# A change to a kernel

A Trainium2 kernel in Tile. Each change is traced through the code before it is run; then its result is given, and at the end why.

## The inputs

From the reference program:

~~~python
D_MODEL = 1024
BATCH = 1
SEQ = 4096
DEPTH = 2
DEC_BATCH = 8
DEC_SEQ = 16
PAST_LEN = 2048
CHUNK = 64
N_A_LAYERS = DEPTH // 2
N_B_LAYERS = DEPTH - N_A_LAYERS
D_RNN = D_MODEL
N_RG_BLOCKS = 4
RG_BLOCK = D_RNN // N_RG_BLOCKS
CONV_WIDTH = 4
RG_C = 8.0
N_HEADS = 16
HEAD_DIM = 64
N_KV_HEADS = 2
GROUP = N_HEADS // N_KV_HEADS
WINDOW = 128
WIN_CHUNKS = WINDOW // CHUNK
EPS = 1e-6
kernel_name = "yoco_rglru_swa_sink_stream_step"
_drawn_inputs = setup_inputs
def setup_inputs(seed: int = 0) -> dict:
    key = jax.random.key(seed)
    ks = iter(jax.random.split(key, 32))
    nrm = lambda shape, scale: jax.random.normal(next(ks), shape, jnp.float32) * scale
    f32 = jnp.float32
    kv_len = min(WINDOW, PAST_LEN)
    u = jax.random.uniform(next(ks), (N_A_LAYERS, D_RNN), f32, 0.9, 0.999)
    a_base = u ** (1.0 / RG_C)
    a_lambda = jnp.log(a_base) - jnp.log1p(-a_base)
    return {
        "x_prompt": nrm((BATCH, SEQ, D_MODEL), 1.0),
        "x_sample": nrm((DEC_BATCH, DEC_SEQ, D_MODEL), 1.0),
        "cache_k": nrm((DEC_BATCH, kv_len, N_KV_HEADS, HEAD_DIM), 1.0),
        "cache_v": nrm((DEC_BATCH, kv_len, N_KV_HEADS, HEAD_DIM), 1.0),
        "state_conv": nrm((N_A_LAYERS, DEC_BATCH, CONV_WIDTH - 1, D_RNN), 1.0),
        "state_rglru": nrm((N_A_LAYERS, DEC_BATCH, D_RNN), 0.5),
        "a_norm": 1.0 + nrm((N_A_LAYERS, D_MODEL), 0.02),
        "a_w_in": nrm((N_A_LAYERS, D_MODEL, 2 * D_RNN), D_MODEL ** -0.5),
        "a_conv_w": nrm((N_A_LAYERS, CONV_WIDTH, D_RNN), CONV_WIDTH ** -0.5),
        "a_conv_b": nrm((N_A_LAYERS, D_RNN), 0.02),
        "a_gate_a_w": nrm((N_A_LAYERS, N_RG_BLOCKS, RG_BLOCK, RG_BLOCK), RG_BLOCK ** -0.5),
        "a_gate_a_b": nrm((N_A_LAYERS, D_RNN), 0.02),
        "a_gate_x_w": nrm((N_A_LAYERS, N_RG_BLOCKS, RG_BLOCK, RG_BLOCK), RG_BLOCK ** -0.5),
        "a_gate_x_b": nrm((N_A_LAYERS, D_RNN), 0.02),
        "a_lambda": a_lambda,
        "a_w_out": nrm((N_A_LAYERS, D_RNN, D_MODEL), D_RNN ** -0.5),
        "kv_norm": 1.0 + nrm((D_MODEL,), 0.02),
        "w_kv": nrm((D_MODEL, 2 * N_KV_HEADS * HEAD_DIM), D_MODEL ** -0.5),
        "k_norm": 1.0 + nrm((HEAD_DIM,), 0.02),
        "b_norm": 1.0 + nrm((N_B_LAYERS, D_MODEL), 0.02),
        "b_w_in": nrm((N_B_LAYERS, D_MODEL, 2 * N_HEADS * HEAD_DIM), D_MODEL ** -0.5),
        "q_norm": 1.0 + nrm((N_B_LAYERS, HEAD_DIM), 0.02),
        "sinks": nrm((N_B_LAYERS, N_HEADS), 0.5),
        "b_w_out": nrm((N_B_LAYERS, N_HEADS * HEAD_DIM, D_MODEL), (N_HEADS * HEAD_DIM) ** -0.5),
    }
def setup_inputs(seed=0):
    import zlib
    import numpy as np
    out = dict(_drawn_inputs(seed))
    spreads = {}
    factors = {'a_norm': 2.806,
     'a_gate_a_b': 8.0,
     'a_gate_x_b': 7.769,
     'kv_norm': 2.813,
     'k_norm': 2.894,
     'b_norm': 8.0,
     'q_norm': 8.0,
     'sinks': 34.256}
    for name, (base, spread) in spreads.items():
        noise = np.random.default_rng([zlib.crc32(name.encode()), seed]).standard_normal(out[name].shape)
        drawn = base * np.exp(spread * noise) if base else spread * noise
        out[name] = __import__('jax').numpy.asarray(drawn.astype(out[name].dtype))
    for name, factor in factors.items():
        out[name] = (out[name] * factor).astype(out[name].dtype)
    return out
~~~

## The kernel

This version passes the check below. Parts that the changes do not touch are left out, as marked.

~~~python
from contextlib import ExitStack
import concourse.bass as bass
import concourse.tile as tile
from concourse import mybir
from concourse.masks import make_identity
from concourse._compat import with_exitstack
F16 = mybir.dt.float16
BF16 = mybir.dt.bfloat16
F32 = mybir.dt.float32
U32 = mybir.dt.uint32
I32 = mybir.dt.int32
AF = mybir.ActivationFunctionType
OP = mybir.AluOpType
AX = mybir.AxisListType.X
PSUM = bass.MemoryType.PSUM
DRAM = bass.MemoryType.DRAM
P = 128
KT = 8
NB = 256
NS = 128
EPS = 1e-6
# ... lines 22 to 26 left out
    def col(self):
        self.ncol = getattr(self, "ncol", 0) + 1
        return self.cols[:, self.ncol - 1:self.ncol]
# ... lines 30 to 37 left out
    nc.vector.tensor_scalar(p.bitcast(U32), p.bitcast(U32), 0x7F800000, None, op0=OP.bitwise_and)
    return p
def rsqrt(e, v, scale, eps, tag):
    nc = e.nc
    w = list(v.shape)
    x = e.sm.tile(w, F32, name="rx" + tag)
    y = e.sm.tile(w, F32, name="ry" + tag)
    t = e.sm.tile(w, F32, name="rt" + tag)
    if isinstance(eps, float):
        nc.vector.tensor_scalar(x, v, scale, eps, op0=OP.mult, op1=OP.add)
    else:
        nc.vector.scalar_tensor_tensor(x, v, scale, eps, op0=OP.mult, op1=OP.add)
    nc.vector.tensor_scalar(t.bitcast(U32), x.bitcast(U32), 1, None, op0=OP.logical_shift_right)
    nc.vector.tensor_scalar(y.bitcast(I32), t.bitcast(I32), -1.0, float(0x5F3759DF), op0=OP.mult, op1=OP.add)
    nc.vector.tensor_scalar(x, x, -0.5, None, op0=OP.mult)
    for _ in range(3):
        nc.vector.tensor_tensor(t, y, y, op=OP.mult)
        nc.vector.tensor_tensor(t, t, x, op=OP.mult)
        nc.vector.scalar_tensor_tensor(y, t, 1.5, y, op0=OP.add, op1=OP.mult)
    return y
def absmax_rows(e, mx, fac, tag):
    m1 = e.sm.tile([P, 1], F32, name="m1" + tag)
    e.nc.vector.tensor_tensor_reduce(mx, mx, fac, scale=1.0, scalar=2.0 ** -100, op0=OP.mult, op1=OP.max, accum_out=m1)
    return m1
def absmax_all(e, m1, tag):
    nc = e.nc
    ps = e.ps_s.tile([P, 512], F32, name="pss")[:, :P]
    nc.tensor.matmul(ps, m1.to_broadcast([P, P]), e.ident, start=True, stop=True)
    m2 = e.sm.tile([P, 1], F32, name="m2" + tag)
    nc.vector.tensor_reduce(m2, ps, axis=AX, op=OP.max)
# ... lines 68 to 71 left out
    nc.vector.tensor_scalar(m.bitcast(U32), m.bitcast(U32), 0x7F800000, None, op0=OP.bitwise_and)
    s = e.sm.tile([P, 1], F32, name="is" + tag)
    nc.vector.tensor_scalar(s.bitcast(I32), m.bitcast(I32), -1.0, float((2 * 127 + 6 + up) << 23), op0=OP.mult, op1=OP.add)
    return s, m
class Prep:
    def __init__(self, e, w, src, ranges, ends, pool, act=()):
# ... lines 78 to 82 left out
        self.raw = [w[:, k + 2] for k in range(n_in)]
# ... lines 84 to 86 left out
        self.src = src[:, n_in:]
        self.mx = e.sm.tile([P, len(ranges)], F32, name=f"mx{len(ranges)}", bufs=2 if len(ranges) < 8 else 3)
# ... lines 89 to 93 left out
        for i, (k, c0, c1) in enumerate(self.ranges):
            if k in pieces and k in self.act:
                junk = e.tmp.tile([P, 512], BF16, name="junk", bufs=1)[:, :c1 - c0]
# ... lines 97 to 115 left out
    def finish(self):
        e, nc, w = self.e, self.e.nc, self.w
        wid = w.shape[2]
        s_, si = e.col(), e.col()
# ... lines 120 to 125 left out
        for i, (k, c0, c1) in enumerate(self.ranges[self.pool:], self.pool):
            r = self.raw[k][:, c0:c1]
            nc.gpsimd.tensor_tensor(r, r, gs[:, i:i + 1].to_broadcast([P, c1 - c0]), op=OP.mult)
        for i, (k, c0, c1) in enumerate(self.ranges):
            f, r = w[:, k].bitcast(F16), self.raw[k][:, c0:c1]
            hi, lo = f[:, c0:c1], f[:, wid + c0:wid + c1]
# ... lines 132 to 138 left out
def part(w, k, a, c0, c1):
    n = w.shape[-1]
    return w[:, k].bitcast(F16)[:, a * n + c0:a * n + c1]
def prep_slot(e, slot, src, fac, facabs, ends, wid=512, pool=6, act=()):
# ... lines 143 to 201 stand in the diff
        pass
def weave(gens, sides):
    i = 0
    for f in sides.get(0, ()):
        f()
    for g in gens:
        for _ in g:
            i += 1
            for f in sides.get(i, ()):
                f()
    return i
def dyn_scale(e, mx, tag):
    nc = e.nc
    with e.tc.high_priority():
        s, p = inv_scale(e, absmax_rows(e, mx, e.one8[:, 0:mx.shape[1]], tag), 13, tag)
    si = e.sm.tile([P, 1], F32, name="di" + tag)
    nc.vector.tensor_scalar(si, p, 2.0 ** -13 / XS, None, op0=OP.mult)
    return s, si
# ... lines 220 to 226 stand in the diff
    nc.scalar.activation(t, t, AF.Exp, scale=-1.0)
    nc.vector.tensor_scalar(z, t, 2.0, None, op0=OP.add)
# ... lines 229 to 233 left out
        nc.vector.tensor_tensor(acc, acc, z2, op=OP.mult)
        nc.vector.tensor_scalar(acc, acc, 1.0 / d, None, op0=OP.add)
    nc.vector.tensor_tensor(acc, acc, z, op=OP.mult)
# ... lines 237 to 250 left out
    e.sstate = e.keep.tile([P, NB], F32, name="sstate")
# ... lines 252 to 265 left out
        setattr(e, nm, e.keep.tile([P, w, KT], F32, name=nm))
# ... lines 267 to 292 left out
    work = e.sm.tile([P, 20], F32, name="pairw")
# ... lines 294 to 317 left out
def a_pair_gates(e, p):
    nc = e.nc
    _, gi = e.prep[p][1].finish()
# ... lines 321 to 325 left out
    e.wO = [prep_slot(e, 5 + o, e.ins["a_w_out"][o], e.one8, e.one8, ends[:, 2 * o:2 * o + 2], act=(0,)[o:]) for o in range(2)]
def a_out_finish(e):
    e.soi = [w.finish()[1] for w in e.wO]
    e.wO = [w.w for w in e.wO]
class BlockA:
    def __init__(self, e, bi):
        self.e, self.bi = e, bi
# ... lines 333 to 381 stand in the diff
        W = e.wA[p]
        ps = e.ps_m.tile([P, 2, NB], F32, name="pm")[:, :, :n]
        for t in range(2):
# ... lines 385 to 397 stand in the diff
            self.hg = [hg[:, 2 * q:2 * q + 2] for q in range(4)]
        js = slice(2 * p, 2 * p + 2)
        px = self.proj(p, 0, mid)
        if self.sample:
# ... lines 402 to 427 left out
        self.st[p] = [xc, xhl]
    def silu(self, p):
        e, n, nc = self.e, self.n, self.e.nc
        pg = self.proj(p, 1)
# ... lines 432 to 435 left out
    def gates(self, p):
# ... lines 437 to 439 left out
        pr = e.ps_g.tile([P, 2, NB], F32, name="pg")[:, :, :n]
        pi = e.ps_g.tile([P, 2, NB], F32, name="pg")[:, :, :n]
        for w_, ps in enumerate((pr, pi)):
            for t in range(2):
                run(mm3(e, ps[:, t], lambda k, a: part(e.gW[p // 2][:, p % 2], w_, a, 256 * k + t * P, 256 * k + t * P + P), lambda k, b: xhl[:, b, k], range(2)))
        tr = e.tmp.tile([P, 2, NB], F32, name="tr", bufs=1)[:, :, :n]
# ... lines 446 to 455 left out
        nc.vector.scalar_tensor_tensor(th, tr, 1.0, th, op0=OP.add, op1=OP.mult)
# ... lines 457 to 478 left out
        hg = self.hg[p]
        for t in range(2):
            j = 2 * p + t
            nc.vector.scalar_tensor_tensor(hg[:, t], h[:, t], e.chg[:, 0, j:j + 1], v[:, t], op0=OP.mult, op1=OP.mult)
        e.anchor = nc.vector.tensor_reduce(self.mx[:, p:p + 1], hg, axis=mybir.AxisListType.XY, op=OP.max,
                                           apply_absolute_value=True), act
    def split(self):
# ... lines 486 to 499 stand in the diff
            nc.scalar.activation(hi, src, AF.Copy, scale=s)
            nc.vector.scalar_tensor_tensor(lo, src, s, hi, op0=OP.mult, op1=OP.subtract)
# ... lines 502 to 543 stand in the diff
        a_pair_gload(e, 1)
    a_pair_gin(e, 0)
    for p in range(4):
        bs.conv(p)
# ... lines 548 to 577 left out
    prev = b0
    wb = b_weights(e)
    for i in range(1, e.nblk):
        b = blocks[i]
        nxt = blocks[i + 1] if i + 1 < e.nblk else None
        first, last = i == 1, nxt is None
# ... lines 584 to 593 left out
        b.silu(0)
        if last:
# ... lines 596 to 603 stand in the diff
        b.silu(1)
        step()
# ... lines 606 to 617 stand in the diff
        if first:
            a_out_finish(e)
        if last:
            e.wG.append(b_fetch(e, "g0", 2))
        b.gates(1)
        step()
        if last:
            e.wKV = b_fetch(e, "kv", "4a")
# ... lines 626 to 652 stand in the diff
                e.store(e.outs["p_conv"], e.hist)
            b.silu(3)
            step()
# ... lines 656 to 688 stand in the diff
def b_eps(e, s, cols):
    nc = e.nc
    t = e.sm.tile([P, 1], F32, name="epst")
    nc.vector.tensor_scalar(t, s, XS, None, op0=OP.mult)
    nc.vector.tensor_tensor(t, t, t, op=OP.mult)
    nc.vector.tensor_scalar(t, t, EPS, None, op0=OP.mult)
    nc.vector.tensor_copy(cols, t.to_broadcast(list(cols.shape)))
def b_group(e, name, src, fac, facabs):
    nc = e.nc
    wid = src.shape[2]
    dst = e.dram.tile([P, KT, wid], F32, name=name)
    def piece(k):
        t = e.tmp.tile([P, 512], F32, name="bw")[:, :wid]
        e.load(t, src[:, k])
        return t
    mx = e.sm.tile([P, KT], F32, name="mx8", bufs=3)
# ... lines 705 to 711 left out
    for _ in range(3):
# ... lines 713 to 716 left out
    s_, si = e.col(), e.col()
# ... lines 718 to 722 left out
        hi, lo = (w.bitcast(F16)[:, a * wid:a * wid + wid] for a in range(2))
        nc.scalar.activation(hi, t, AF.Copy, scale=gs[:, k:k + 1])
# ... lines 725 to 760 left out
    src = e.wb[name]
# ... lines 762 to 767 left out
    store = e.wp.tile([P, 2048], F32, name="w4b")
# ... lines 769 to 784 left out
    nc.vector.tensor_reduce(fm, f, axis=AX, op=OP.max, apply_absolute_value=True)
# ... lines 786 to 803 left out
    e.fcs = k([P, 1])
    nc.vector.tensor_tensor(e.fcs, e.gqc, Fs, op=OP.mult)
# ... lines 806 to 813 left out
    e.vs = k([P, 1])
# ... lines 815 to 817 left out
    nc.vector.tensor_tensor(e.vns, e.vs, e.ukv, op=OP.mult)
# ... lines 819 to 824 left out
    e.oi = []
# ... lines 826 to 832 left out
class BlockB:
    def __init__(self, e, bi, before=None):
        self.e, self.bi = e, bi
        self.sample = bi < 0
        self.n = NS if self.sample else NB
        self.V, self.Q, self.PT, self.hl = {}, {}, {}, None
        self.kT = e.tmp.tile([P, 4, 384], F16, name="kT")
        self.ss, self.kf, self.qf = {}, {}, []
# ... lines 841 to 861 stand in the diff
        x = self.lhs(st)
        yield from mm3(e, ps, lambda k, b: x(k, b), lambda k, a: part(e.wKV, k, a, 0, 256), range(KT))
        kf = e.tmp.tile([P, 2, 64], F32, name="kf")
        nc.scalar.activation(kf, ps[:, 0:128].rearrange("p (h d) -> p h d", d=64), AF.Copy)
        vt = e.tmp.tile([P, 2, 128], F16, name="vt", bufs=4)
        sc = e.vns if self.sample else e.vs12
# ... lines 868 to 877 stand in the diff
        for i in range(2):
            for j in range(2):
                e.load(vx[64 * j:64 * j + 64, i], vt[64 * i:64 * i + 64])
        self.V[st] = vt, vx
        self.kf[st] = kf
    def sums(self, st):
        if st not in self.ss:
            self.ss[st] = self.e.sm.tile([P, 18], F32, name="ss18")
        return self.ss[st]
    def last(self, st):
        return not self.sample and self.bi == self.e.nblk - 1 and st == 1
    def q(self, st, g):
        e, nc = self.e, self.e.nc
        ps = e.ps_m.tile([P, 512], F32, name="pm")
        x = self.lhs(st)
# ... lines 893 to 899 stand in the diff
        if g and not self.sample:
            self.qk_norm(st)
    def qk_norm(self, st):
# ... lines 903 to 907 left out
        if self.sample or self.last(st):
            nc.vector.tensor_tensor(self.ko, kf, e.gk.unsqueeze(1).to_broadcast([P, 2, 64]), op=OP.mult)
            dst = e.outs["s_new" if self.sample else "p_kv"]
# ... lines 911 to 913 left out
        nc.vector.tensor_tensor(kf, kf, fk.unsqueeze(1).to_broadcast([P, 2, 64]), op=OP.mult)
# ... lines 915 to 923 left out
        for g in range(2):
            qf = self.qf.pop(0)
            qh = e.tmp.tile([P, 8, 2, 64], F16, name="qh")
            nc.vector.tensor_tensor(qf, qf, bc(r[:, 8 * g:8 * g + 8], 64), op=OP.mult)
# ... lines 928 to 934 stand in the diff
            nc.sync.dma_start_transpose(out=qr, in_=qh.rearrange("p a b c -> p (a b c)"))
            if self.sample:
                qs = e.tmp.tile([P, 8, 8, 16], F16, name="qT", bufs=4)
                nc.vector.tensor_copy(qs, qr.rearrange("p h (b t) -> p b h t", t=16))
# ... lines 939 to 943 left out
    def gate(self, p):
        e, n, nc = self.e, self.n, self.e.nc
        if p == 0:
            self.sg = e.big.tile([P, KT, NB], F32, name="hg")
        W = e.wG[p // 2]
# ... lines 949 to 955 stand in the diff
        nc.vector.scalar_tensor_tensor(sg, sg, 1.0, ps, op0=OP.add, op1=OP.mult)
    def scores(self, st, c):
        e, nc = self.e, self.e.nc
        k0 = 128 * st + 64 * c
        lo = 0 if st or self.before else 128 - 64 * c
        C = slice(max(lo, 128 - 128 * c), 192 - 128 * c)
        T = slice(max(lo, 64 * c), 128 + 64 * c)
        hi0, loC = (0, 192) if c == 0 else (64, 0)
        self.PT[st, c] = []
        for g in range(2):
            qT = self.Q[st, g].rearrange("p a c y t -> p a c (y t)")
            negm = e.sm.tile([P, 4], F32, name="negm")
            den = e.sm.tile([P, 4], F32, name="den")
# ... lines 969 to 975 stand in the diff
                                         self.kT[:, 2 * g + x, k0 + lo:k0 + 192], start=x == 0, stop=x == 1)
                for y in range(2):
                    j = j2 + y
                    h = 4 * g + j
                    nc.vector.tensor_tensor_reduce(s_[:, y, lo:192], ps[:, y, lo:192], e.bias[:, lo:],
                                                   scale=e.nsf[:, h:h + 1], scalar=e.nsink[:, h:h + 1], op0=OP.add,
                                                   op1=OP.min, accum_out=negm[:, j:j + 1])
                    nc.scalar.activation(s_[:, y, lo:192], s_[:, y, lo:192], AF.Exp, bias=negm[:, j:j + 1], scale=-1.0,
                                         accum_out=den[:, j:j + 1])
# ... lines 985 to 1021 left out
    def split(self, q0, q1):
        e, nc = self.e, self.e.nc
        if self.hl is None:
            self.hl = e.big.tile([P, 2, KT, NB], F16, name="hghl")
        sl = (slice(None), slice(None), slice(q0, q1))
        og, hi = self.sg[sl], self.hl[:, 0][sl]
        nc.scalar.activation(hi, og, AF.Copy)
        nc.gpsimd.tensor_tensor(self.hl[:, 1][sl], og, hi, op=OP.subtract)
    def sample_scores(self, j):
# ... lines 1031 to 1041 stand in the diff
        nc.gpsimd.memset(ph[:, :, 256:384], 0.0)
        yield
# ... lines 1044 to 1050 stand in the diff
                ql = self.Q[0, g][:, b].rearrange("p h t -> p (h t)")
                for h in range(2):
# ... lines 1053 to 1055 left out
            for g in range(2):
                nc.vector.tensor_tensor_reduce(s2[:, g], ps[:, g, 0:144], e.bias_s[:, g], scale=e.nsfs[:, g:g + 1],
                                               scalar=e.nsink_s[:, g:g + 1], op0=OP.add, op1=OP.min,
                                               accum_out=negm[:, g:g + 1])
# ... lines 1060 to 1072 left out
    def sample_values(self, j):
# ... lines 1074 to 1088 left out
            return
        pv = po.rearrange("p b (i t) -> p b i t", t=16)
# ... lines 1091 to 1108 stand in the diff
    d = e.sm.tile(w, F32, name=f"d{w[1]}")
    r = e.sm.tile(w, F32, name=f"ri{w[1]}")
    nc.vector.tensor_tensor(d, negm, nsink, op=OP.subtract)
    nc.scalar.activation(d, d, AF.Exp)
    nc.vector.tensor_tensor(d, d, den, op=OP.add)
    nc.vector.tensor_scalar(d, d, 2.0 ** -10, None, op0=OP.mult)
    nc.vector.reciprocal(r, d)
    return r
# ... lines 1117 to 1125 stand in the diff
    tail.split()
    with after(e, bs.loaded):
        e.store(e.outs["p_h"], e.carry)
    run(bs.kv(0))
    run(bs.q(0, 1))
    bs.qk_norm(0)
    e.wOb = []
# ... lines 1133 to 1139 left out
    run(bs.gate(1))
    step(0)
    step(1)
    run(bs.gate(2))
# ... lines 1144 to 1150 stand in the diff
    tail.out(3)
    step(1, 2)
    bs.sample_values(0)
# ... lines 1154 to 1156 left out
    last, nxt = None, b0
    for i in range(e.nblk + 1):
        b = nxt
        nxt = BlockB(e, i + 1, b) if i + 1 < e.nblk else None
        sides = {}
        at = lambda i, f: sides.setdefault(i, []).append(f)
        def score_at(gen, first, step, n=4):
            for j in range(n):
                at(int(first + step * j), lambda: next(gen, None))
        def value_at(blk, u, pos):
            at(pos, lambda: blk.values(*u))
# ... lines 1168 to 1175 stand in the diff
            value_at(last, (1, 0), 8)
            value_at(last, (1, 1), 20)
        else:
            at(5, lambda: step(2))
# ... lines 1180 to 1186 left out
        if nxt:
# ... lines 1188 to 1190 left out
            value_at(b, (0, 1), 50)
        else:
            for j, u in enumerate(units):
                score_at(b.scores(*u), 22 + 8 * j, 2)
# ... lines 1195 to 1207 stand in the diff
@with_exitstack
def tile_kernel(ctx, tc, ins, outs):
    nc = tc.nc
    e = Env()
    e.nc, e.tc, e.ins, e.outs = nc, tc, ins, outs
    e.nblk = ins["xp"].shape[0]
    pool = lambda name, bufs, **k: ctx.enter_context(tc.tile_pool(name=name, bufs=bufs, **k))
    e.keep = pool("keep", 1)
    e.sm = pool("sm", 2)
    e.wp = pool("wp", 1)
    e.big = pool("big", 1)
    e.dram = pool("dram", 1, space=DRAM)
# ... lines 1220 to 1227 stand in the diff
    make_identity(nc, e.ident)
    nc.vector.tensor_scalar(e.ident, e.ident, XS, None, op0=OP.mult)
# ... lines 1230 to 1247 stand in the diff
        layer_b(e, prev, tail)
def pack(inputs):
    import numpy as np
    g = {k: np.asarray(v) for k, v in inputs.items()}
    c = np.ascontiguousarray
# ... lines 1253 to 1260 stand in the diff
    r["a_gates"] = c(wg.transpose(1, 3, 0, 2, 4).reshape(4, P, 2, 512))
    r["a_w_out"] = c(g["a_w_out"][0].reshape(KT, P, 2, 512).transpose(2, 1, 0, 3))
# ... lines 1263 to 1267 left out
    bw = g["b_w_in"][0]
# ... lines 1269 to 1281 left out
    ps = f(16) * f(2) ** (np.arange(1, 17) // 2).astype(f)
    sl = (slopes * ps).astype(f)
    same = lambda a: np.broadcast_to(a[None], (P, a.size))
    pair = lambda a: np.repeat(a.reshape(8, 2).T, 64, 0)
# ... lines 1286 to 1289 left out
    bias_s = -sl.reshape(2, 8).T[:, None, :, None] * ds[None, :, None, :]
    sinks = g["sinks"][0]
    r["b_consts"] = c(np.concatenate([
        same(g["q_norm"][0]), same(g["k_norm"]), same(np.append(ps, np.ones(2, f))), pair(-1 / ps), bias, pair(sinks),
# ... lines 1294 to 1308 stand in the diff
    s = np.concatenate([old, new], 2)
    return (c(yp), c(ys), c(pkv[0]), c(pkv[1]), c(chan(o["p_conv"])[None, None]), c(chan(o["p_h"])[None, None]),
            c(s[0]), c(s[1]), c(chan(o["s_conv"])[None]), c(chan(o["s_h"])[None]))
def kernel(**inputs):
# ... lines 1313 to 1316 left out
    ins = {n: nc.dram_tensor(f"in_{n}_dram", a.shape, mybir.dt.from_np(a.dtype), kind="ExternalInput").ap()
           for n, a in packed.items()}
    shapes = out_shapes(packed["xp"].shape[0])
    outs = {n: nc.dram_tensor(f"out_{n}_dram", s, F32, kind="ExternalOutput").ap() for n, s in shapes.items()}
# ... lines 1321 to 1324 left out
~~~

## The check

Each version is built for the chip and then run in the instruction-level simulator with its race detector on. The run must end, and the outputs must be finite and agree with the reference within bounds. A version can fail by a data race, a semaphore race, a deadlock, NaN or inf, wrong values, a read of memory that it has not written, or a refusal by the build. The simulator fills memory that was never written with NaN and refuses most reads of bytes that still belong to an earlier tile. Tile gives a tile its slot at its first write; tiles of one tag take their slots in the order in which the code first writes them, while other ready work may be reordered; a deadlock over slots is found when the kernel is built.

## Change 1, to the kernel above

~~~diff
--- before.py
+++ after.py
@@ -143,59 +143,34 @@
     w = e.wp.tile([P, KT, wid], F32, name=f"w{slot}")
     p = Prep(e, w, src, [(k, 0, wid) for k in range(KT)], ends, pool, act)
     return p.factors(fac, facabs) if ends is not None else p
-def col_sums(e, sq, n, ss_ps):
-    nc = e.nc
-    for st in range(n // P):
-        for i, q in enumerate(sq):
-            nc.tensor.matmul(ss_ps[:, st:st + 1], q[:, st * P:(st + 1) * P], e.ones, start=i == 0, stop=i == len(sq) - 1)
-def add_squares(e, acc, x, n):
-    nc = e.nc
-    q = e.tmp.tile([P, 2, NB], F32, name="sq" if acc is not None else e.t_acc, bufs=2 if acc is not None else e.b_acc)[:, :, :n]
-    nc.gpsimd.tensor_tensor(q, x, x, op=OP.mult)
-    if acc is None:
-        return q
-    nc.gpsimd.tensor_tensor(acc, acc, q, op=OP.add)
-    return acc
-def fold(e, acc, n, one=None):
-    if one is None:
-        one = e.tmp.tile([P, NB], F32, name=e.t_one, bufs=e.b_one)[:, :n]
-    e.nc.gpsimd.tensor_tensor(one, acc[:, 0], acc[:, 1], op=OP.add)
-    return one
-def sum_squares(e, xts, n):
-    acc = None
-    for x in xts:
-        acc = add_squares(e, acc, x, n)
-    return fold(e, acc, n)
-def rstd_of(e, sq, n, out):
-    nc = e.nc
-    ps = e.ps_s.tile([P, 512], F32, name="pss")
-    col_sums(e, sq, n, ps)
-    nc.vector.tensor_copy(out, rsqrt(e, ps[:, :n // P], 1.0, EPS, "x"))
-def bcast_rows(e, r, n):
-    nc = e.nc
-    ps = e.ps_s.tile([P, 512], F32, name="pss")
-    for st in range(n // P):
-        nc.tensor.matmul(ps[:, st * P:(st + 1) * P], r[:, st:st + 1].to_broadcast([P, P]), e.ident, start=True, stop=True)
-    sb = e.tmp.tile([P, NB], F32, name="Rb", bufs=1)[:, :n]
-    nc.scalar.activation(sb, ps[:, :n], AF.Copy)
-    return sb
-def normed(e, xts, R, n):
-    nc = e.nc
-    out = []
-    for x in xts:
-        t = e.tmp.tile([P, 2, NB], F32, name="sq")[:, :, :n]
-        nc.gpsimd.tensor_tensor(t, x, R.unsqueeze(1).to_broadcast([P, 2, n]), op=OP.mult)
-        hl = e.tmp.tile([P, 2, 2, NB], F16, name="xn", bufs=e.n_xn)
-        nc.scalar.activation(hl[:, 0, :, :n], t, AF.Copy)
-        e.xn_lo.tensor_tensor(hl[:, 1, :, :n], t, hl[:, 0, :, :n], op=OP.subtract)
-        out.append(hl)
-    return out
-def mm3(e, ps, w, x, ks):
+def rstd_of(e, a, b, out):
+    nc = e.nc
+    w = list(out.shape)
+    x, y, t = (e.sm.tile(w, F32, name=f"r{c}n{w[1]}", bufs=2 if w[1] < 4 else 1) for c in "xyt")
+    if b is None:
+        nc.vector.tensor_scalar(x, a, 1024 * EPS, None, op0=OP.add)
+    else:
+        nc.vector.scalar_tensor_tensor(x, a, 1024 * EPS, b, op0=OP.add, op1=OP.add)
+    nc.vector.tensor_scalar(t.bitcast(U32), x.bitcast(U32), 1, None, op0=OP.logical_shift_right)
+    nc.vector.tensor_scalar(y.bitcast(I32), t.bitcast(I32), -1.0, float(0x5F3759DF + (11 << 23)), op0=OP.mult, op1=OP.add)
+    nc.vector.tensor_scalar(x, x, -0.5 * 2.0 ** -22, None, op0=OP.mult)
+    for i in range(3):
+        nc.vector.tensor_tensor(t, y, y, op=OP.mult)
+        nc.vector.tensor_tensor(t, t, x, op=OP.mult)
+        last = nc.vector.scalar_tensor_tensor(out if i == 2 else y, t, 1.5, y, op0=OP.add, op1=OP.mult)
+    return last
+def pair_rows(e, x, r, hi, lo):
+    e.nc.scalar.activation(hi, x, AF.Copy, scale=r)
+    e.nc.vector.scalar_tensor_tensor(lo, x, r, hi, op0=OP.mult, op1=OP.subtract)
+def squares(e, x, out):
+    junk = e.tmp.tile([P, 512], BF16, name="junk", bufs=1)
+    e.nc.scalar.activation(junk, x, AF.Square, accum_out=out)
+def mm3(e, ps, w, x, ks, every=None):
     nc = e.nc
     for i, k in enumerate(ks):
         for j, (a, b) in enumerate(PASSES):
             nc.tensor.matmul(ps, w(k, a), x(k, b), start=(i == 0 and j == 0), stop=(i == len(ks) - 1 and j == 2))
-        if i % (2 if ps.shape[-1] > NB else 4) == (1 if ps.shape[-1] > NB else 3):
+        if (i + 1) % (every or (2 if ps.shape[-1] > NB else 4)) == 0:
             yield
 def run(gen):
     for _ in gen:
@@ -220,7 +195,7 @@
 def a_weights_head(e):
     nc = e.nc
     v = e.vec
-    work = e.tmp.tile([P, NB], F32, name="ssum", bufs=1)
+    work = e.tmp.tile([P, 2, NB], F32, name="tr", bufs=1).rearrange("p a b -> p (a b)")
     t, z, z2, acc = (work[:, KT * i:KT * i + KT] for i in range(4))
     lam = v[:, V_LAM]
     nc.scalar.activation(t, lam, AF.Abs)
@@ -333,49 +308,31 @@
         self.sample = bi < 0
         self.n = NS if self.sample else NB
         self.st = {}
-        self.acc = self.half = None
+        self.col = 2 * e.nblk if self.sample else 2 * bi
         self.src = e.ins["xs"] if self.sample else e.ins["xp"][bi]
-    def load_x(self, p):
+    def load(self):
         e = self.e
-        t = e.tmp.tile([P, 2, NB], F32, name="xt", bufs=e.n_xt)[:, :, :self.n]
-        e.load(t, self.src[:, 2 * p:2 * p + 2, :])
-        return t
-    def load(self, early=False):
-        e, n = self.e, self.n
-        if early and self.sample:
-            x = e.big.tile([P, KT, NB], F32, name="hg")[:, :, :n]
-            self.x = [x[:, 2 * p:2 * p + 2] for p in range(4)]
-            for h in range(2):
-                e.load(x[:, 4 * h:4 * h + 4], self.src[:, 4 * h:4 * h + 4])
-        else:
-            self.x = [self.load_x(p) for p in range(4)]
-        if not early:
-            self.sq = sum_squares(e, self.x, n)
-    def rstd(self, early=False):
-        e, n, nc = self.e, self.n, self.e.nc
-        self.r = e.sm.tile([P, 2], F32, name="r0")
-        if not early:
-            rstd_of(e, [self.sq], n, self.r[:, :n // P])
-            return
-        ps = [e.ps_g.tile([P, 512], F32, name="pg") for _ in range(n // P)]
-        for p in range(4):
-            q = e.tmp.tile([P, 2, NB], F32, name="sq")[:, :, :n]
-            if self.sample:
-                nc.scalar.activation(q, self.x[p], AF.Square)
-            else:
-                nc.gpsimd.tensor_tensor(q, self.x[p], self.x[p], op=OP.mult)
-            for t in range(2):
-                for st in range(n // P):
-                    nc.tensor.matmul(ps[st][:, 0:1], q[:, t, st * P:(st + 1) * P], e.ones, start=p == 0 and t == 0,
-                                     stop=p == 3 and t == 1)
-        with e.tc.high_priority():
-            for st in range(n // P):
-                nc.vector.tensor_copy(self.r[:, st:st + 1], ps[st][:, 0:1])
-            r = self.r[:, :n // P]
-            self.ready = nc.vector.tensor_copy(r, rsqrt(e, r, 1.0, EPS, "x"))
+        self.x = [e.tmp.tile([P, 1024], F32, name="xt", bufs=2) for _ in range(self.n // P)]
+        for st, x in enumerate(self.x):
+            e.load(x, self.src[st])
+    def rstd(self):
+        e, w = self.e, self.n // P
+        self.r = e.sm.tile([P, 2], F32, name="r0")[:, :w]
+        ss = e.sm.tile([P, 2], F32, name="ss0")[:, :w]
+        self.xp = []
+        for st, x in enumerate(self.x):
+            hi = e.tmp.tile([P, 1024], F16, name="xp", bufs=3)
+            self.xp.append(hi)
+            e.nc.scalar.activation(hi.bitcast(BF16), x, AF.Square, accum_out=ss[:, st:st + 1])
+        self.ready = rstd_of(e, ss, None, self.r)
     def norm(self):
-        e, n = self.e, self.n
-        self.xn = normed(e, self.x, bcast_rows(e, self.r, n), n)
+        e, nc = self.e, self.e.nc
+        self.xn = e.tmp.tile([P, 2, KT, NB], F16, name="xn", bufs=2)
+        for st, x in enumerate(self.x):
+            hi, lo = self.xp[st], e.tmp.tile([P, 1024], F16, name="xp", bufs=3)
+            pair_rows(e, x, self.r[:, st:st + 1], hi, lo)
+            for a, t in enumerate((hi, lo)):
+                nc.sync.dma_start_transpose(out=self.xn[:, a, :, st * P:(st + 1) * P], in_=t)
         self.mx = e.sm.tile([P, 4], F32, name="amax")
     def proj(self, p, half, mid=None):
         e, n = self.e, self.n
@@ -385,13 +342,13 @@
             if t and mid:
                 mid()
             c = 2 * half + t
-            run(mm3(e, ps[:, t], lambda k, a: part(W, k, a, c * P, c * P + P), lambda k, b: self.xn[k // 2][:, b, k % 2, :n],
+            run(mm3(e, ps[:, t], lambda k, a: part(W, k, a, c * P, c * P + P), lambda k, b: self.xn[:, b, k, :n],
                 range(KT)))
         return ps
     def conv(self, p, mid=None):
         e, n, nc = self.e, self.n, self.e.nc
         if p == 0 and self.sample:
-            hg = [e.tmp.tile([P, 2, NB], F32, name="xt", bufs=e.n_xt).rearrange("p a (b c) -> p (a b) c", b=2) for _ in range(2)]
+            hg = [e.tmp.tile([P, 512], F32, name="bw").rearrange("p (b c) -> p b c", b=4) for _ in range(2)]
             self.hg = [hg[q // 2][:, q % 2 * 2:q % 2 * 2 + 2] for q in range(4)]
         elif p == 0:
             hg = e.big.tile([P, KT, NB], F32, name="hg")
@@ -486,14 +443,11 @@
         e, n, nc = self.e, self.n, self.e.nc
         s, si = dyn_scale(e, self.mx, "h")
         if self.sample:
-            h = [e.tmp.tile([P, 2, 2, NB], F16, name="xn", bufs=e.n_xn).rearrange("p a b c -> p a (b c)") for _ in range(2)]
-            h = [t.rearrange("p a (k n) -> p a k n", k=4) for t in h]
-            self.hl = [[h[k // 4][:, x, k % 4] for k in range(KT)] for x in range(2)]
-            pair = lambda p, x: h[p // 2][:, x, p % 2 * 2:p % 2 * 2 + 2]
+            h = e.tmp.tile([P, 2, KT, NB], F16, name="xn", bufs=2)
         else:
             h = e.big.tile([P, 2, KT, NB], F16, name="hghl")
-            self.hl = [[h[:, x, k] for k in range(KT)] for x in range(2)]
-            pair = lambda p, x: h[:, x, 2 * p:2 * p + 2]
+        self.hl = h
+        pair = lambda p, x: h[:, x, 2 * p:2 * p + 2, :n]
         for p in range(4):
             src = self.hg[p]
             hi, lo = (pair(p, x) for x in range(2))
@@ -502,42 +456,35 @@
         self.inv = e.sm.tile([P, 2], F32, name="oinv")
         for o in range(2):
             nc.vector.tensor_tensor(self.inv[:, o:o + 1], si, e.soi[o], op=OP.mult)
-    def out(self, o):
-        e, n, nc, hl = self.e, self.n, self.e.nc, self.hl
-        ps = e.ps_m.tile([P, 2, NB], F32, name="pm")[:, :, :n]
-        W = e.wO[o // 2]
-        for t in range(2):
-            c = (o % 2) * 2 + t
-            run(mm3(e, ps[:, t], lambda k, a: part(W, k, a, c * P, c * P + P), lambda k, b: hl[b][k],
-                range(KT)))
-        x = self.load_x(o)
-        dve = nc.vector.scalar_tensor_tensor(x, ps, self.inv[:, o // 2:o // 2 + 1], x, op0=OP.mult, op1=OP.add)
+    def out(self, u):
+        e, nc, h = self.e, self.e.nc, self.hl
+        st, o = divmod(u, 2)
+        if st * P >= self.n:
+            return
+        ps = e.ps_m.tile([P, 512], F32, name="pm")
+        W = e.wO[o]
+        run(mm3(e, ps, lambda k, a: h[:, a, k, st * P:(st + 1) * P], lambda k, b: part(W, k, b, 0, 512), range(KT)))
+        x = e.tmp.tile([P, 512], F32, name=e.t_res, bufs=e.b_res)
+        e.load(x, self.src[st, :, 512 * o:512 * o + 512])
+        dve = nc.vector.scalar_tensor_tensor(x, ps, self.inv[:, o:o + 1], x, op0=OP.mult, op1=OP.add)
         e.anchor = dve, e.anchor[1]
-        e.store(e.x1[self.bi][:, 2 * o:2 * o + 2, :], x)
-        self.acc = add_squares(e, self.acc, x, n)
-        if o == 3:
-            self.acc = fold(e, self.acc, n)
-    def half_sum(self):
-        e = self.e
-        self.half = fold(e, self.acc, self.n, e.sstate)
-        self.acc = None
-    def rstd1(self):
-        e, n = self.e, self.n
-        c = e.nblk * 2 if self.sample else 2 * self.bi
-        rstd_of(e, [self.acc] if self.half is None else [self.half, self.acc], n, e.r1[:, c:c + n // P])
+        e.store(e.x1[self.bi][st, :, 512 * o:512 * o + 512], x)
+        squares(e, x, e.r1s[:, o, self.col + st:self.col + st + 1])
+def rstd1(e, c0, c1):
+    rstd_of(e, e.r1s[:, 0, c0:c1], e.r1s[:, 1, c0:c1], e.r1[:, c0:c1])
 def layer_a(e):
     bs = BlockA(e, -1)
     blocks = [BlockA(e, i) for i in range(e.nblk)]
     b0 = blocks[0]
-    bs.load(True)
-    bs.rstd(True)
+    bs.load()
+    bs.rstd()
     bs.norm()
     a_weights_head(e)
     with after(e, bs.ready):
         a_pair_load(e, 0)
-    b0.load(True)
+    b0.load()
     a_pair_in(e, 0)
-    b0.rstd(True)
+    b0.rstd()
     with after(e, b0.ready):
         a_pair_gload(e, 0)
         a_pair_load(e, 1)
@@ -596,8 +543,9 @@
             e.wQ.append(b_fetch(e, "q0", 0))
         step()
         prev.gates(3)
-        if i == 2:
-            b0.rstd1()
+        if nxt:
+            nxt.load()
+            nxt.rstd()
         step()
         b.conv(1, step)
         step()
@@ -606,12 +554,12 @@
         if last:
             e.wQ.append(b_fetch(e, "q1", 1))
         b.gates(0)
+        if nxt:
+            nxt.norm()
         step()
         b.conv(2, step)
         if not first:
             prev.split()
-        if nxt:
-            nxt.load()
         step()
         b.silu(2)
         step()
@@ -626,27 +574,19 @@
         if first:
             bs.split()
             b.conv(3)
-            nxt.rstd()
             b.silu(3)
             prev.split()
-            for o in range(4):
+            for o in range(2):
                 bs.out(o)
             for o in range(4):
                 prev.out(o)
-                if o == 0:
-                    nxt.norm()
-                if o == 1:
-                    bs.rstd1()
+            rstd1(e, 2 * e.nblk, 2 * e.nblk + 1)
             b.gates(2)
             cache_load(e)
         else:
             for o in range(1 if last else 4):
                 prev.out(o)
                 step()
-                if o == 1 and nxt:
-                    nxt.rstd()
-            if nxt:
-                nxt.norm()
             b.conv(3, step)
             step()
             if last:
@@ -656,33 +596,31 @@
             if last:
                 e.wG.append(b_fetch(e, "g1", 3))
                 break
-            prev.rstd1()
             b.gates(2)
             step()
             if i == 3:
                 cache_max(e)
         prev = b
+    rstd1(e, 0, 2 * e.nblk - 4)
     b.gates(2)
     prev.out(1)
     b.gates(3)
-    prev.half_sum()
     return prev, b
 def cache_load(e):
     nc = e.nc
-    mx = e.sm.tile([P, 6], F32, name="mxc", bufs=1)
-    for i in range(6):
-        t = e.tmp.tile([P, 2, NB], F32, name="sq")
-        if i < 4:
-            e.load(t, e.ins["cache_kT"][:, 2 * i:2 * i + 2])
+    mx = e.sm.tile([P, 3], F32, name="mxc", bufs=1)
+    for i in range(3):
+        t = e.tmp.tile([P, 1024], F32, name="xt", bufs=2)
+        if i < 2:
+            e.load(t.rearrange("p (b k) -> p b k", b=4), e.ins["cache_kT"][:, 4 * i:4 * i + 4])
         else:
-            j = i - 4
-            e.load(t, e.ins["cache_vT"][:, 4 * j:4 * j + 4].rearrange("p (a b) d -> p a (b d)", a=2))
-        nc.vector.tensor_reduce(mx[:, i:i + 1], t, axis=mybir.AxisListType.XY, op=OP.max, apply_absolute_value=True)
+            e.load(t.rearrange("p (b d) -> p b d", b=8), e.ins["cache_vT"])
+        nc.vector.tensor_reduce(mx[:, i:i + 1], t, axis=AX, op=OP.max, apply_absolute_value=True)
     e.gqc, e.mk, e.mv = e.col(), e.col(), e.col()
     nc.vector.tensor_scalar(e.gqc, e.vec[:, V_QN, 0:1], 0.125, None, op0=OP.mult)
     gqa = e.sm.tile([P, 1], F32, name="gqa", bufs=1)
     nc.scalar.activation(gqa, e.gqc, AF.Abs)
-    e.mc = [absmax_rows(e, mx[:, 0:4], gqa.to_broadcast([P, 4]), "c"), absmax_rows(e, mx[:, 4:6], e.one8[:, 0:2], "c")]
+    e.mc = [absmax_rows(e, mx[:, 0:2], gqa.to_broadcast([P, 2]), "c"), absmax_rows(e, mx[:, 2:3], e.one8[:, 0:1], "c")]
 def cache_max(e):
     for c, m in zip((e.mk, e.mv), e.mc):
         e.nc.vector.tensor_scalar(c, absmax_all(e, m, "c"), 1.0 / XS, None, op0=OP.mult)
@@ -841,21 +779,24 @@
         self.before, self.after = before, None
         if before:
             before.after = self
-    def load_x(self, p, c0=0, c1=None):
+    def load_x(self, st, o):
         e = self.e
-        c1 = c1 or self.n
-        t = e.tmp.tile([P, 2, NB], F32, name="xt", bufs=e.n_xt)[:, :, :c1 - c0]
-        self.loaded = e.load(t, e.x1[self.bi][:, 2 * p:2 * p + 2, c0:c1])
+        t = e.tmp.tile([P, 512], F32, name="xt", bufs=e.b_res)
+        self.loaded = e.load(t, e.x1[self.bi][st, :, 512 * o:512 * o + 512])
         return t
-    def load(self):
-        self.x = [self.load_x(p) for p in range(4)]
     def norm(self):
-        e, n = self.e, self.n
-        c = 2 * e.nblk if self.sample else 2 * self.bi
-        R = bcast_rows(e, e.r1[:, c:c + n // P], n)
-        self.xn = normed(e, self.x, R, n)
+        e, nc = self.e, self.e.nc
+        col = 2 * e.nblk if self.sample else 2 * self.bi
+        self.xn = e.tmp.tile([P, 2, KT, NB], F16, name="xn", bufs=1)
+        for st in range(self.n // P):
+            for o in range(2):
+                x = self.load_x(st, o)
+                xp = e.tmp.tile([P, 2, 512], F16, name="xp")
+                pair_rows(e, x, e.r1[:, col + st:col + st + 1], xp[:, 0], xp[:, 1])
+                for a in range(2):
+                    nc.sync.dma_start_transpose(out=self.xn[:, a, 4 * o:4 * o + 4, st * P:(st + 1) * P], in_=xp[:, a])
     def lhs(self, st):
-        return lambda k, a: self.xn[k // 2][:, a, k % 2, st * P:(st + 1) * P]
+        return lambda k, a: self.xn[:, a, k, st * P:(st + 1) * P]
     def kv(self, st):
         e, nc = self.e, self.e.nc
         ps = e.ps_m.tile([P, 512], F32, name="pm")[:, :256]
@@ -868,10 +809,10 @@
         nc.scalar.activation(vt[:, 0], ps[:, 128:256], AF.Copy, scale=sc)
         nc.vector.scalar_tensor_tensor(vt[:, 1], ps[:, 128:256], sc, vt[:, 0], op0=OP.mult, op1=OP.subtract)
         if self.sample or self.last(st):
-            kvo = e.tmp.tile([P, NB], F32, name="Rb", bufs=1)
+            kvo = e.tmp.tile([P, NB], F32, name="kvo", bufs=1)
             self.ko, self.vo = kvo[:, 0:128].rearrange("p (h d) -> p h d", d=64), kvo[:, 128:256]
             nc.vector.tensor_scalar(self.vo, ps[:, 128:256], e.ukv, None, op0=OP.mult)
-        sq = e.tmp.tile([P, 2, NB], F32, name="sq")[:, 0, 0:128].rearrange("p (h d) -> p h d", d=64)
+        sq = e.tmp.tile([P, 2, NB], F32, name="sq", bufs=1)[:, 0, 0:128].rearrange("p (h d) -> p h d", d=64)
         nc.gpsimd.tensor_tensor(sq, kf, kf, op=OP.mult)
         nc.vector.tensor_reduce(self.sums(st)[:, 16:18], sq, axis=AX, op=OP.add)
         vx = e.tmp.tile([P, 2, 2, 128], F16, name="vx", bufs=4)
@@ -893,7 +834,7 @@
         yield from mm3(e, ps, lambda k, b: x(k, b), lambda k, a: part(e.wQ[g], k, a, 0, 512), range(KT))
         qf = e.tmp.tile([P, 8, 64], F32, name="qf")
         nc.scalar.activation(qf, ps.rearrange("p (h d) -> p h d", d=64), AF.Copy)
-        sq = e.tmp.tile([P, 2, NB], F32, name="sq").rearrange("p a (h d) -> p (a h) d", d=64)
+        sq = e.tmp.tile([P, 2, NB], F32, name="sq", bufs=1).rearrange("p a (h d) -> p (a h) d", d=64)
         nc.gpsimd.tensor_tensor(sq, qf, qf, op=OP.mult)
         nc.vector.tensor_reduce(self.sums(st)[:, 8 * g:8 * g + 8], sq, axis=AX, op=OP.add)
         self.qf.append(qf)
@@ -928,7 +869,7 @@
             nc.scalar.activation(qh[:, :, 0], qf, AF.Copy)
             nc.gpsimd.tensor_tensor(qh[:, :, 1], qf, qh[:, :, 0], op=OP.subtract)
             if self.sample or not self.before:
-                qr = e.tmp.tile([P, 2, NB], F32, name="sq").rearrange("p a b -> p (a b)").bitcast(F16)
+                qr = e.tmp.tile([P, 2, NB], F32, name="sq", bufs=1).rearrange("p a b -> p (a b)").bitcast(F16)
             else:
                 qr = e.tmp.tile([P, 2, 2, 384], F16, name="cc", bufs=1).rearrange("p a b c -> p (a b c)")[:, 0:KT * P]
             qr = qr.rearrange("p (a b) -> p a b", b=P)
@@ -949,7 +890,7 @@
         ps = e.ps_m.tile([P, 2, NB], F32, name="pm")[:, :, :n]
         for t in range(2):
             c = (p % 2) * 2 + t
-            yield from mm3(e, ps[:, t], lambda k, a: part(W, k, a, c * P, c * P + P), lambda k, b: self.xn[k // 2][:, b, k % 2, :n],
+            yield from mm3(e, ps[:, t], lambda k, a: part(W, k, a, c * P, c * P + P), lambda k, b: self.xn[:, b, k, :n],
                 range(KT))
         sg = self.sg[:, 2 * p:2 * p + 2, :n]
         nc.scalar.activation(sg, ps, AF.Tanh, scale=e.bsg[p // 2])
@@ -969,7 +910,7 @@
             ss = []
             for j2 in (0, 2):
                 ps = e.ps_a.tile([P, 2, 256], F32, name="pa")
-                s_ = e.tmp.tile([P, 2, 256], F32, name="s", bufs=4)
+                s_ = e.tmp.tile([P, 2, 192], F32, name="s", bufs=4)
                 for y in range(2):
                     for x in range(2):
                         nc.tensor.matmul(ps[:, y, lo:192], qT[:, j2 + y, c],
@@ -1031,11 +972,11 @@
         e, nc = self.e, self.e.nc
         kT = self.kT[:, :, P:2 * P]
         c_ = e.tmp.tile([P, 2, 2, 384], F16, name="cc", bufs=1) if j % 2 else e.cc0
-        raw = e.tmp.tile([P, 2, 256], F32, name="s", bufs=4)
+        raw = e.tmp.tile([P, 2, 256], F32, name="sq", bufs=1)
         e.load(raw, e.ins["cache_kT"][:, 2 * j:2 * j + 2])
-        rv = e.tmp.tile([P, 2, 256], F32, name="s", bufs=4)
-        e.load(rv[:, :, 0:128], e.ins["cache_vT"][:, 2 * j:2 * j + 2])
-        for src, x0, x1, f in ((raw, 0, 256, e.fcs), (rv[:, :, 0:128], 256, 384, e.vs)):
+        rv = e.tmp.tile([P, 2, 192], F32, name="s", bufs=4)[:, :, 0:128]
+        e.load(rv, e.ins["cache_vT"][:, 2 * j:2 * j + 2])
+        for src, x0, x1, f in ((raw, 0, 256, e.fcs), (rv, 256, 384, e.vs)):
             nc.scalar.activation(c_[:, :, 0, x0:x1], src, AF.Copy, scale=f)
             nc.vector.scalar_tensor_tensor(c_[:, :, 1, x0:x1], src, f, c_[:, :, 0, x0:x1], op0=OP.mult, op1=OP.subtract)
         ph = e.tmp.tile([P, 4, 384], F16, name="ph")
@@ -1044,7 +985,7 @@
         for x in range(2):
             b = 2 * j + x
             ps = e.ps_a.tile([P, 2, 256], F32, name="pa")
-            s2 = e.tmp.tile([P, 2, 256], F32, name="s", bufs=4)[:, :, 0:144]
+            s2 = e.tmp.tile([P, 2, 192], F32, name="s", bufs=4)[:, :, 0:144]
             negm = e.sm.tile([P, 2], F32, name="negms")
             den = e.sm.tile([P, 2], F32, name="dens")
             for g in range(2):
@@ -1091,18 +1032,19 @@
         for i in range(KT):
             og = self.sg[:, i, 32 * (j - 1):32 * (j + 1)].rearrange("p (b t) -> p b t", t=16)
             nc.vector.scalar_tensor_tensor(og, pv[:, :, i], OGS, og, op0=OP.mult, op1=OP.mult)
-    def out(self, o, c0=0, c1=None):
+    def out(self, u):
         e, nc, hl = self.e, self.e.nc, self.hl
-        c1 = c1 or self.n
+        st, o = divmod(u, 2)
+        if st * P >= self.n:
+            return
         dst = e.outs["ys"] if self.sample else e.outs["yp"][self.bi]
-        ps = e.ps_m.tile([P, 2, NB], F32, name="pm")[:, :, :c1 - c0]
-        W = e.wOb[o // 2]
-        for t in range(2):
-            c = (o % 2) * 2 + t
-            yield from mm3(e, ps[:, t], lambda k, a: part(W, k, a, c * P, c * P + P), lambda k, b: hl[:, b, k, c0:c1], range(KT))
-        x = self.load_x(o, c0, c1)
-        nc.vector.scalar_tensor_tensor(x, ps, e.oi[o // 2][self.sample], x, op0=OP.mult, op1=OP.add)
-        e.store(dst[:, 2 * o:2 * o + 2, c0:c1], x)
+        ps = e.ps_m.tile([P, 512], F32, name="pm")
+        W = e.wOb[o]
+        yield from mm3(e, ps, lambda k, a: hl[:, a, k, st * P:(st + 1) * P], lambda k, b: part(W, k, b, 0, 512), range(KT),
+                       1 if self.sample else 2)
+        x = self.load_x(st, o)
+        nc.vector.scalar_tensor_tensor(x, ps, e.oi[o][self.sample], x, op0=OP.mult, op1=OP.add)
+        e.store(dst[st, :, 512 * o:512 * o + 512], x)
 def softmax_inv(e, negm, nsink, den):
     nc = e.nc
     w = list(den.shape)
@@ -1117,9 +1059,8 @@
 def layer_b(e, prev, tail):
     e.store(e.outs["s_old"], e.ins["cache_tail"])
     bs = BlockB(e, -1)
-    bs.load()
+    bs.norm()
     b_consts(e, bs.loaded)
-    bs.norm()
     prev.out(2)
     prev.out(3)
     run(bs.q(0, 0))
@@ -1144,7 +1085,6 @@
     step(0, 2)
     run(bs.gate(3))
     b0 = BlockB(e, 0)
-    b0.load()
     b0.norm()
     tail.out(2)
     step(1)
@@ -1168,8 +1108,8 @@
             at(pos, lambda: blk.split(P * u[0] + 64 * u[1], P * u[0] + 64 * u[1] + 64))
         if b is None:
             value_at(last, (1, 0), 0)
-            value_at(last, (1, 1), 10)
-            weave([last.out(o, P * st, P * st + P) for st in range(2) for o in range(4)], sides)
+            value_at(last, (1, 1), 4)
+            weave([last.out(u) for u in range(4)], sides)
             break
         if last is not None:
             score_at(last.scores(1, 1), 0, 3)
@@ -1195,13 +1135,11 @@
             value_at(b, (0, 0), 38)
             value_at(b, (0, 1), 45)
         if nxt:
-            at(36, nxt.load)
             at(36, nxt.norm)
         dense = [b.kv(0), b.kv(1)] + [b.q(st, g) for st in range(2) for g in range(2)]
         old = last or bs
         if last is None:
-            at(2, prev.rstd1)
-            at(6, tail.rstd1)
+            at(6, lambda: rstd1(e, 2 * e.nblk - 4, 2 * e.nblk))
             at(19, lambda: bs.split(0, NS))
         weave(dense + [b.gate(p) for p in range(4)] + [old.out(o) for o in range(4)], sides)
         last = b
@@ -1220,8 +1158,6 @@
     e.load = lambda o, i: nc.sync.dma_start(o, i)
     e.store = lambda o, i: nc.sync.dma_start(o, i)
     e.cols = e.keep.tile([P, 96], F32, name="cols")
-    e.ones = e.col()
-    nc.vector.memset(e.ones, 1.0 / 1024)
     e.one8 = e.keep.tile([P, KT], F32, name="one8")
     nc.vector.memset(e.one8, 1.0)
     e.ident = e.keep.tile([P, P], F32, name="ident")
@@ -1230,18 +1166,17 @@
     e.vec = e.keep.tile([P, 12, KT], F32, name="vec")
     nc.sync.dma_start(e.vec, ins["vecs"])
     e.r1 = e.keep.tile([P, 2 * e.nblk + 1], F32, name="r1")
-    e.x1 = {b: e.dram.tile([P, KT, NB if b >= 0 else NS], F32, name=f"x1_{b}") for b in range(-1, e.nblk)}
+    e.r1s = e.keep.tile([P, 2, 2 * e.nblk + 1], F32, name="r1s")
+    e.x1 = {b: e.dram.tile([2 if b >= 0 else 1, P, 1024], F32, name=f"x1_{b}") for b in range(-1, e.nblk)}
     ctx.enter_context(tc.manual_schedule(engines={mybir.EngineType.PE}))
     with ExitStack() as a:
-        e.n_xt, e.n_xn, e.xn_lo = 6, 8, nc.vector
-        e.t_acc, e.b_acc, e.t_one, e.b_one = "sr", 1, "ssum", 1
+        e.t_res, e.b_res = "xr", 2
         e.tmp = a.enter_context(tc.tile_pool(name="tmpa", bufs=2))
         psum = lambda name, bufs: a.enter_context(tc.tile_pool(name=name, bufs=bufs, space=PSUM))
         e.ps_m, e.ps_g, e.ps_s = psum("psm", 5), psum("psg", 2), psum("pss", 1)
         prev, tail = layer_a(e)
     with ExitStack() as b:
-        e.n_xt, e.n_xn, e.xn_lo = 4, 4, nc.gpsimd
-        e.t_acc, e.b_acc, e.t_one, e.b_one = "s", 4, "s", 4
+        e.t_res, e.b_res = "xt", 3
         e.tmp = b.enter_context(tc.tile_pool(name="tmpb", bufs=2, reuse_waits="tile"))
         psum = lambda name, bufs: b.enter_context(tc.tile_pool(name=name, bufs=bufs, space=PSUM, reuse_waits="tile"))
         e.ps_m, e.ps_a, e.ps_v, e.ps_s = psum("psm", 3), psum("psa", 2), psum("psv", 2), psum("psb", 1)
@@ -1253,8 +1188,8 @@
     r = {}
     xp = g["x_prompt"][0]
     nb = xp.shape[0] // NB
-    r["xp"] = c(xp.reshape(nb, NB, KT, P).transpose(0, 3, 2, 1))
-    r["xs"] = c(g["x_sample"].reshape(NS, KT, P).transpose(2, 1, 0))
+    r["xp"] = c(xp.reshape(nb, 2, P, 1024))
+    r["xs"] = c(g["x_sample"].reshape(1, P, 1024))
     w = g["a_w_in"][0].reshape(KT, P, 2, 4, 256)
     r["a_w_in"] = c(w.transpose(3, 1, 0, 2, 4).reshape(4, P, KT, 512))
     wg = np.stack([g["a_gate_a_w"][0], g["a_gate_x_w"][0]], 0).reshape(2, 4, 2, P, 256)
@@ -1294,15 +1229,15 @@
         group(-1 / ps), bias_s.reshape(P, 288), group(sinks)], 1).astype(f))
     return r
 def out_shapes(nb):
-    return {"yp": (nb, P, KT, NB), "ys": (P, KT, NS), "p_kv": (P, 2, 2, 64), "s_new": (P, 2, 2, 64),
+    return {"yp": (nb, 2, P, 1024), "ys": (1, P, 1024), "p_kv": (P, 2, 2, 64), "s_new": (P, 2, 2, 64),
             "s_old": (2, 8, 112 * 128), "p_conv": (P, KT, 3), "p_h": (P, KT), "s_conv": (P, KT, 8, 3), "s_h": (P, KT, 8)}
 def unpack(o):
     import numpy as np
     c = np.ascontiguousarray
     chan = lambda a: a.transpose(*range(2, a.ndim), 1, 0).reshape(*a.shape[2:], 1024)
     nb = o["yp"].shape[0]
-    yp = o["yp"].transpose(0, 3, 2, 1).reshape(1, nb * NB, 1024)
-    ys = o["ys"].transpose(2, 1, 0).reshape(8, 16, 1024)
+    yp = o["yp"].reshape(1, nb * NB, 1024)
+    ys = o["ys"].reshape(8, 16, 1024)
     pkv = o["p_kv"].transpose(1, 0, 2, 3)[:, None]
     old = o["s_old"].reshape(2, 8, 112, 2, 64)
     new = o["s_new"].transpose(1, 0, 2, 3).reshape(2, 8, 16, 2, 64)
~~~

### Trace

1. The diff in its own order:
 - The sums of squares by matmul go. `rstd_of` becomes DVE arithmetic; `pair_rows` and `squares` are new; `mm3` gains `every`.
 - `a_weights_head` takes its work area from tag "tr".
 - BlockA `load`/`rstd`/`norm`: rows on partitions, tags "xt" (2), "xp" (3), "xn" (2), DMA transposes into `xn`.
 - The sample `hg` moves to tag "bw"; the sample split takes tag "xn".
 - BlockA `out` swaps operands, stores rows, and puts sums in `r1s`; `rstd1` is a function.
 - `layer_a` moves load/rstd/norm of `nxt`; `cache_load` uses "xt".
 - BlockB `norm`, "xn" (1), "xp" (2), "sq" (1), "kvo", "s" narrowed to 192.
 - BlockB `out` by unit; weave positions; host layouts.

2. `rstd_of` numerically. The input is S, a sum over 1024 channels, plus `1024 * EPS`. The seed adds `11 << 23`, a factor 2^11. The removed path gave rsqrt(S/1024) times XS through `e.ident`, which is 32·XS·rsqrt(S). The 6 in `(2 * 127 + 6 + up)`, used after a matmul with the XS-scaled identity, implies XS = 64, so 32·64 = 2^11. The Newton factor `-0.5 * 2.0 ** -22` turns y² x into -0.5·z²·S. The integer 1597463007 + 92274688 = 1689737695 is below 2^31. The scale matches.

3. Transposes. `out=self.xn[:, a, :, st * P:(st + 1) * P]` is [128, 8, 128] from a [128, 1024] F16 tile, giving channel 128k+p at [p, k]. The weights use the same order, `reshape(KT, P, ...)`. The dtype is 2 bytes, the partition count is a multiple of 16, and offsets are st·256 bytes with a 512-byte step, so 32-byte alignment holds. The destination is SBUF. The Trainium skill says two transposing streams must be serialised; all of these are issued from `nc.sync`, one stream, so that hazard does not arise.

4. Slots of "xp" in phase A: does norm block itself? Sample: hi in slot 0, lo in slot 1. A full block: hi0 and hi1 from `rstd`, then lo0 in the third slot. lo1 needs a slot after the transposes of st 0, which need only the `xn` slot. `hi` is first written by Square, then fully overwritten by `pair_rows`, then transposed. No cycle. "xt" holds two 4 KiB tiles, released by `pair_rows`; `cache_load` asks for three in turn after `nxt.norm`.

5. Slots of "xn" in phase A. First trip of the loop: tiles come as bs, b0, b1, then b2 from `nxt.norm()` after `b.gates(0)`, then the sample `h` from `bs.split()`. Two slots hold b1 and b2, so `h` waits for b1, whose last readers are the matmuls of `b.conv(3)` and `b.silu(3)`, later in the code. Is that a cycle on the in-order PE? Before those matmuls, `bs.split` puts only the `absmax_all` matmul on PE, which needs `bs.mx`, not `h`. The conv and silu matmuls need "pm" slots (5) and `b.xn`. The readers of `h`, `bs.out`, come after. ACT and DVE work that is ready may pass the waiting write, so `h` gets its slot when silu(3) has read b1. It is a wait, not a cycle. A middle trip: one slot for b, one for nxt.

6. Tag "bw" in phase A: `bs.hg` takes two tiles of 2 KiB, both default slots, from `bs.gates` to `bs.split` late in trip 1. `b_group` also writes "bw" and its `absmax_all` may sit on PE. If a `step()` in trip 1 reached that matmul before `bs.split`, the PE would wait for a load that waits for the split, whose own matmul is behind it. Whether `step` does work while `first` holds lies in lines 584 to 593 and in `b_weights`, which are left out. The printed `first` branch calls none, but the shared part does call `step()`. This stays open as the main risk; the printed lines do not complete a cycle.

7. BlockA `out`. `divmod(u, 2)`: u=0 is (0,0), u=3 is (1,1). Sample calls are 0 and 1, st 0 only. Stationary `h[:, a, k, 128 st:...]` is [128,128], moving `part(W, k, b, 0, 512)` is 512 columns, output one full bank. For the sample only `:n` of `h` is written and only 0:128 read. `accum_out` goes to `r1s[:, o, col+st]`, one column per unit, fp32.

8. `r1` timing, nblk = 16. Column 32 (sample) is computed after `bs.out(0)`, `bs.out(1)` and read by `bs.norm`. `rstd1(e, 0, 28)` covers blocks 0 to 13, all out by then. Block 14 outputs 2 and 3 run in `layer_b`, tail output 3 is printed before the weave, and `rstd1(28, 32)` runs at position 6. The earliest reader of column 28 is the norm of block 14, far later. Tail outputs 0 and 1 would be in left-out lines.

9. BlockB "xn" with one slot. Yields: kv 2 each makes 4, q 4 each makes 20, gates 4 each makes 36. `nxt.norm` at 36 fires after the last gate yield, which follows its last matmul on `b.xn`. `b0.norm` follows `run(bs.gate(3))`. The single slot is free in code order.

10. BlockB `out` and the weave. Each unit yields 8/2 = 4, four units 16, total 52. The sample with `every` 1 yields 8 for each of two units, also 16, so positions 38, 45, 50 are reached. Final trip: units (1,0) at 0 and (1,1) at 4; outputs u = 2, 3 start after yield 8, so rows 128 to 255 of `hl` are split before their matmuls. The split for rows 0 to 127 was done at 38/45 of the previous weave.

11. "sq" with one slot: q and kv squares, the sample `qr`, and `raw` each are written and consumed before the next in code order. What the non-sample `qr` does afterwards is in left-out lines; its "cc" twin already lives on one slot for both g. "s" at width 192: C ends at 192, T at 192, `rv` reads 0:128, `s2` 0:144. `kvo` is a new tag, written by `self.vo` before its store.

12. Space per partition. Phase A drops 12+16+4+2+1+1 = 36 KiB and takes xt 8, xp 6, xn 16, xr 4 = 34 KiB. Phase B drops 8+8+4+8+1 = 29 KiB and takes 6+4+8+2+6+1+1 = 28 KiB. Neither grows.

13. `cache_load`: `4 * i:4 * i + 4` of kT gives 4·256 = 1024 columns, vT 8·128 = 1024. The maxima use columns 0:2 and 2:3, each with a factor of equal width. Host layouts: `xp.reshape(nb, 2, P, 1024)` matches the row-wise stores and plain reshape in `unpack`.

14. Weighing. Values, layouts, transposes and yield counts agree. The riskiest printed access is the sample `h` in "xn", closed by `b.silu(3)` standing before `bs.out(o)` on PE. The remaining danger is a slot deadlock through "bw", dependent on unseen lines. The forecast is a pass, with a build-time deadlock as the alternative.

Verdict before the run: it passes the check (chance of passing: 64 in 100).

### Result

The version passed the check. It also gave the right result on a Trainium2 chip.

## Why change 1 passed

A near version read memory that it had not written, or went out of bounds:

~~~text
RuntimeError: Attempt to read data for sbuf tensor hghl_32878 (id: 3277) accessed memory that's potentially conflicting with
  - hghl_31865 (line 966, id: 3167)
~~~

From that version to this one:

~~~diff
--- before.py
+++ after.py
@@ -1109,5 +1109,5 @@
         if b is None:
             value_at(last, (1, 0), 0)
-            value_at(last, (1, 1), 10)
+            value_at(last, (1, 1), 4)
             weave([last.out(u) for u in range(4)], sides)
             break
~~~

The riskiest spot is the last weave. `mm3` on a 512-wide `ps` with `every` 2 yields 4 times per unit, so `last.out(0)` and `last.out(1)` end at yield 8. `last.out(2)` then reads `hl[:, a, k, st * P:(st + 1) * P]`, columns 128 to 255. `value_at(last, (1, 1), 4)` puts the `split` of columns 192 to 255 after yield 4, and unit (1, 0) splits 128 to 191 at 0, so all are written before the first read.

The near version had 10. There, `last.out(2)` issues k = 0 to 3, 12 matmuls, by yield 10, before that split is emitted. The message fits: the read of `hghl_32878` meets bytes still belonging to `hghl_31865`, the previous tile of that tag. It does not name the matmul, so the pairing is likely, but only this constant differs.

Before this change, 10 was safe: four `out` calls with 4 yields each covered the first half, so the second began after yield 16. Cutting that to 8 makes the old constant late. The rule comes from the code's order: a side at position i is emitted after yield i, and Tile can only order a read behind a write already in the code.

The trace in hindsight. The forecast was right. Step 10 decided it: 4 yields per unit, units 2 and 3 after yield 8, and the split of unit (1, 1) at 4. It did not say that position 10 would have failed. Step 6 rested on lines left out (`step` and `b_weights`); the pass settles that "bw" gives no deadlock. Step 8's tail outputs 0 and 1 and step 11's later use of `qr` were also left out, and the run showed no fault there. Step 14 ranked the sample `h` in "xn" as riskiest, while the near version's run points to the place of step 10.

To carry over. When a change alters how many units or yields a woven sequence has, recount each fixed position in `sides` against the yield after which the first reader of those columns is emitted.
